# A change to a kernel

A Trainium2 kernel in raw Bass. Each change is traced through the code before it is run; then its result is given, and at the end why.

## The inputs

From the reference program:

~~~python
D_MODEL = 2048
BATCH = 1
SEQ = 256
DEPTH = 1
N_MIXERS = 3
CHUNK = 128
A_WIDTH = D_MODEL
A_HEADS = 8
A_HEAD_DIM = A_WIDTH // A_HEADS
B_WIDTH = D_MODEL
B_GROUPS = 4
B_GROUP_DIM = B_WIDTH // B_GROUPS
POOL_WINDOWS = (2, 4, 8, 16)
C_WIDTH = D_MODEL
CONV_WIDTH = 31
N_EXPERTS = 16
N_GROUPS = 4
EXPERTS_PER_GROUP = N_EXPERTS // N_GROUPS
TOP_K = 2
D_EXPERT = D_MODEL // 2
EXPERT_BLOCK = 128
RMS_EPS = 1e-6
LN_EPS = 1e-5
kernel_name = 'hybrid_gmlp_pool_conformer_grouped_moe'
_drawn_inputs = setup_inputs
def setup_inputs(seed: int = 0) -> dict:
    key = jax.random.key(seed)
    ks = iter(jax.random.split(key, 32))
    nrm = lambda shape, scale: jax.random.normal(next(ks), shape, jnp.float32) * scale
    na, nb, nc = (len(range(m, DEPTH, N_MIXERS)) for m in range(N_MIXERS))
    out_scale = (2.0 * DEPTH) ** -0.5
    return {
        'x': nrm((BATCH, SEQ, D_MODEL), 1.0),
        'norm_mix_g': 1.0 + nrm((DEPTH, D_MODEL), 0.05),
        'norm_ffn_g': 1.0 + nrm((DEPTH, D_MODEL), 0.05),
        'final_g': 1.0 + nrm((D_MODEL,), 0.05),
        'a_w_in': nrm((na, D_MODEL, 2 * A_WIDTH), D_MODEL ** -0.5),
        'a_v_gain': 1.0 + nrm((na, A_WIDTH), 0.05),
        'a_w_s': nrm((na, A_HEADS, CHUNK, CHUNK), 0.5 * CHUNK ** -0.5),
        'a_b_s': 1.0 + nrm((na, A_HEADS, CHUNK), 0.1),
        'a_w_out': nrm((na, A_WIDTH, D_MODEL), A_WIDTH ** -0.5 * out_scale),
        'b_w_in': nrm((nb, D_MODEL, B_WIDTH), D_MODEL ** -0.5),
        'b_w_grp': nrm((nb, B_GROUPS, B_GROUP_DIM, B_GROUP_DIM), B_GROUP_DIM ** -0.5),
        'b_b_grp': nrm((nb, B_GROUPS, B_GROUP_DIM), 0.02),
        'b_scale': 1.0 + nrm((nb, B_WIDTH), 0.1),
        'b_w_out': nrm((nb, B_WIDTH, D_MODEL), B_WIDTH ** -0.5 * out_scale),
        'c_w_in': nrm((nc, D_MODEL, 2 * C_WIDTH), D_MODEL ** -0.5),
        'c_dw_w': nrm((nc, CONV_WIDTH, C_WIDTH), CONV_WIDTH ** -0.5),
        'c_dw_b': nrm((nc, C_WIDTH), 0.02),
        'c_ln_g': 1.0 + nrm((nc, C_WIDTH), 0.05),
        'c_ln_b': nrm((nc, C_WIDTH), 0.02),
        'c_w_out': nrm((nc, C_WIDTH, D_MODEL), C_WIDTH ** -0.5 * out_scale),
        'router_w': nrm((D_MODEL, N_EXPERTS), D_MODEL ** -0.5),
        'router_b': nrm((N_EXPERTS,), 0.01),
        'moe_w_gate': nrm((DEPTH, N_EXPERTS, D_MODEL, D_EXPERT), D_MODEL ** -0.5),
        'moe_w_up': nrm((DEPTH, N_EXPERTS, D_MODEL, D_EXPERT), D_MODEL ** -0.5),
        'moe_w_down': nrm((DEPTH, N_EXPERTS, D_EXPERT, D_MODEL), D_EXPERT ** -0.5 * out_scale),
    }
def setup_inputs(seed=0):
    import zlib
    import numpy as np
    out = dict(_drawn_inputs(seed))
    spreads = {}
    factors = {}
    for name, (base, spread) in spreads.items():
        noise = np.random.default_rng([zlib.crc32(name.encode()), seed]).standard_normal(out[name].shape)
        drawn = base * np.exp(spread * noise) if base else spread * noise
        out[name] = __import__('jax').numpy.asarray(drawn.astype(out[name].dtype))
    for name, factor in factors.items():
        out[name] = (out[name] * factor).astype(out[name].dtype)
    return out
~~~

## The kernel

This version passes the check below. Parts that the changes do not touch are left out, as marked.

~~~python
import concourse.bass as bass
from concourse import mybir
from contextlib import ExitStack
def hybrid_trunk_kernel(nc, x_in, norm_mix_g, norm_ffn_g, final_g, a_w_in, a_v_gain, a_w_s, a_b_s,
                        a_w_out, router_w, router_b, w_gate, w_up, w_down, out):
    f32, f32r, bf16, i32 = mybir.dt.float32, mybir.dt.float32r, mybir.dt.bfloat16, mybir.dt.int32
    ALU = mybir.AluOpType
    ACT = mybir.ActivationFunctionType
    AX = mybir.AxisListType
    P = 128
    SEQ, D = x_in.shape[1], x_in.shape[2]
    NB = SEQ // P
    KD = D // P
    HEADS, CHUNK = a_w_s.shape[1], a_w_s.shape[2]
    HD = D // HEADS
    E, F = w_gate.shape[1], w_gate.shape[3]
    GROUPS = 4
    PER_GROUP = E // GROUPS
    TOK = 64
    BANK = 512
    PIECE = 1024
    RING = 13
    SLOTS = 18
    PIECE_UNITS = KD // 2
    PIECES_IN, PIECES_OUT = 2 * D // PIECE, D // PIECE
    PIECES = PIECES_IN + PIECES_OUT
    V_PARTS = (SEQ // P) * (D // BANK)
    REUSE = 12
    ITEM_UNITS = 24
    STEPS = 16
    KF = F // P
    MORE = 8
    MAX_ITEMS = E + MORE
    RMS_EPS = 1e-6
    BIG = 1e30
    TINY = 1.2e-38
    QUAD = 32
    SET_OF = [0, 1, 0, 1, 1, 0]
    FAR = 1024.0
    with ExitStack() as ctx:
        def sb(name, shape, dt=f32, at=ctx):
            return at.enter_context(nc.sbuf_tensor(name, shape, dt))
        def sem(name):
            return ctx.enter_context(nc.semaphore(name))
        ring = sb("ring", [P, RING, 2048])
        gain_bc = ring[:, RING - 1, :]
        x = sb("x", [P, NB, D])
        ident = sb("ident", [P, P])
        vec_cols = sb("vec_cols", [P, 2 * KD + HEADS])
# ... lines 50 to 58 left out
        act_hi = sb("act_hi", [P, KD, SEQ], f32r, at=mix)
# ... lines 60 to 65 left out
        xg_t = scratch[:, 1024:2048].rearrange("p (b k n) -> p b k n", b=2, k=2)
        vec_raw = scratch[0:2 * KD + HEADS, 2048:2176]
        mix.close()
        routing = ExitStack()
        h2_t = sb("h2_t", [P, KD, SEQ], at=routing)
        routing.close()
        x_row = sb("x_row", [P, 2, BANK])
        xg = sb("xg", [P, KD, TOK])
        sil = sb("sil", [P, BANK])
        hid = sb("hid", [P, BANK])
        hid_t = sb("hid_t", [P, 4, 2 * TOK])
        quarter = sb("quarter", [P, SEQ])
        place = sb("place", [P, NB, 2 * TOK])
        acc = sb("acc", [P, NB, D])
        before = sb("before", [P, P], bf16)
        ones = sb("ones", [P, P], bf16)
        ones_row = sb("ones_row", [P, E])
        q_i = sb("q_i", [P, MORE], i32)
        q_idx = sb("q_idx", [P, MORE, 1])
        fold = sb("fold", [P, E])
        rwg = sb("rwg", [P, KD, QUAD])
        tok_of = sb("tok_of", [P, 2 * TOK])
        tok_i = sb("tok_i", [P, 2 * TOK], i32)
        e_idx = sb("e_idx", [P, 1, E])
        e_i = sb("e_i", [P, E], i32)
        later_i = sb("later_i", [P, PER_GROUP, PER_GROUP], i32)
        wins_from = sb("wins_from", [P, 1, PER_GROUP, PER_GROUP])
        y = sb("y", [P, 2, BANK])
        back = sb("back", [P, SEQ])
        pick = sb("pick", [P, NB, TOK])
        expd = sb("expd", [P, NB, E])
        sel = sb("sel", [P, NB * GROUPS, PER_GROUP])
        red = sb("red", [P, NB, 8])
        diff = sb("diff", [P, NB * GROUPS, PER_GROUP, PER_GROUP])
        beaten = sb("beaten", [P, NB * GROUPS, PER_GROUP])
# ... lines 101 to 104 left out
        gpick = sb("gpick", [P, NB * GROUPS, 1])
        assigned = sb("assigned", [P, NB, E], bf16)
        wsel = sb("wsel", [P, NB, E])
        extra = sb("extra", [P, 1, E])
        upto = sb("upto", [P, 1, E])
        start = sb("start", [P, 1, E])
        qa = sb("qa", [P, MORE, E])
        qsel = sb("qsel", [P, MORE, E])
        qoff = sb("qoff", [P, MORE, E])
        qt = sb("qt", [P, MORE, E])
        rank_of = sb("rank_of", [P, NB, MAX_ITEMS + 2])
        weight_of = sb("weight_of", [P, NB, MAX_ITEMS + 2])
        more_slots = sb("more_slots", [P, SLOTS - RING, 2048])
        ids_f = sb("ids_f", [P, MAX_ITEMS])
        item_expert = sb("item_expert", [P, MAX_ITEMS], i32)
        last_index = sb("last_index", [P, 1], i32)
        bank = [ctx.enter_context(nc.psum_tensor(f"bank{b}", [P, BANK], f32)) for b in range(8)]
        x_loaded = [sem(f"x_loaded{b}") for b in range(4)]
        vecs_loaded = sem("vecs_loaded")
# ... lines 124 to 148 left out
        mixed = sem("mixed")
# ... lines 150 to 154 left out
        consts_ready = sem("consts_ready")
# ... lines 156 to 158 left out
        quarters_done = sem("quarters_done")
# ... lines 160 to 166 left out
        row_a_ready = sem("row_a_ready")
        row_b_ready = sem("row_b_ready")
        row_transposed = sem("row_transposed")
# ... lines 170 to 172 left out
        place_ready = sem("place_ready")
        gathered = sem("gathered")
        xg_ready = sem("xg_ready")
# ... lines 176 to 183 left out
        back_ready = sem("back_ready")
# ... lines 185 to 195 left out
        def slot_of(unit):
            if unit >= SLOTS:
                unit -= REUSE
            return unit + PIECE_UNITS if unit < RING - PIECE_UNITS else unit - (RING - PIECE_UNITS) if unit < RING else unit
        def shared(unit):
            return SLOTS - REUSE <= unit < ITEM_UNITS - REUSE or unit >= SLOTS
        def slot(s):
            return ring[:, s, :] if s < RING else more_slots[:, s - RING, :]
        final_gain = slot(slot_of(0))
        def unit_count(i, unit):
            mixer = PIECES if slot_of(unit) < PIECE_UNITS else 0
            return i * (32 if shared(unit) else 16) + 16 * (mixer + (2 if unit >= SLOTS else 1))
        def step_of(unit):
            return unit // 2 if unit < 2 * PIECE_UNITS else unit - PIECE_UNITS
        block = ctx.enter_context(nc.Block())
        @block.sync
        def _(sp):
            sp.dma_start(vec_raw[0:KD, :], norm_mix_g[0].rearrange("(k p) -> k p", p=P)).then_inc(vecs_loaded, 16)
            sp.dma_start(vec_raw[KD:2 * KD, :], norm_ffn_g[0].rearrange("(k p) -> k p", p=P)).then_inc(vecs_loaded, 16)
            sp.dma_start(vec_raw[2 * KD:2 * KD + HEADS, :], a_b_s[0]).then_inc(vecs_loaded, 16)
            def load_x(c):
                cols = slice(c * BANK, (c + 1) * BANK)
                sp.dma_start(x[:, :, cols], x_v[:, :, cols]).then_inc(x_loaded[c], 16)
            load_x(0)
            for p in range(PIECES):
                for j in range(PIECE_UNITS):
                    if p >= 1:
                        sp.wait_ge(tile_split, KD * (p - 1) + 2 * j + 2)
                    if p < PIECES_IN:
                        c = ((p + 2) % PIECES_IN) * PIECE
# ... lines 226 to 233 left out
            def load_unit(expert, unit):
                dst = slot(slot_of(unit))
                if unit < 2 * PIECE_UNITS:
                    m, w = unit // 2, (gate_v, up_v)[unit % 2]
                    src = w[:, expert, 2 * m:2 * m + 2, :]
                    dst = dst.rearrange("p (k c) -> p k c", k=2)
                    if not isinstance(expert, int):
                        dst = dst.unsqueeze(1)
                else:
                    src = down_v[:, expert, unit - 2 * PIECE_UNITS, :]
                    if not isinstance(expert, int):
                        dst = dst.unsqueeze(1)
                sp.dma_start(dst, src).then_inc(unit_loaded[slot_of(unit)], 16)
            def load_next(i, expert, units):
                for unit in units:
                    if unit >= SLOTS:
                        sp.wait_ge(step_done, i * STEPS + (step_of(unit - REUSE) + 1))
                    elif shared(unit):
                        sp.wait_ge(step_done, i * STEPS + (step_of(unit + REUSE) + 1 - STEPS))
                    else:
                        sp.wait_ge(step_done, i * STEPS + (step_of(unit) + 1 - STEPS))
                    load_unit(expert, unit)
            for unit in range(SLOTS):
                if unit >= RING:
                    sp.wait_ge(tile_used, KD * PIECES)
                elif unit >= RING - PIECE_UNITS:
                    sp.wait_ge(tile_split, KD * (PIECES - 1) + 2 * slot_of(unit) + 2)
                elif slot_of(unit) == RING - 1:
                    sp.wait_ge(v_ready, V_PARTS)
                load_unit(0, unit)
            load_next(1, 1, range(SLOTS - REUSE))
# ... lines 265 to 270 left out
            load_next(2, 2, range(SLOTS - REUSE, ITEM_UNITS))
            sp.wait_ge(tables_ready, 1)
            last_item = sp.value_load(last_index[0:1, 0:1], min_val=E - 1, max_val=MAX_ITEMS - 1)
            with sp.Fori(3, last_item + 1) as i:
# ... lines 275 to 278 left out
            for n in range(2 * NB):
                b, c = n // 2, n % 2 * PIECE
                sp.wait_ge(out_ready, n + 1)
                sp.dma_start(out_v[:, b, c:c + PIECE], acc[:, b, c:c + PIECE]).then_inc(stored, 16)
            sp.wait_ge(stored, 16 * 2 * NB)
        @block.gpsimd
        def _(pool):
            nc.gpsimd.memset(ident[:, :], 0.0).then_inc(pool_step, 1)
            nc.gpsimd.memset(eps[:, :], RMS_EPS).then_inc(pool_step, 1)
            pool.wait_ge(pool_step, 2)
            nc.gpsimd.affine_select(out=ident[:, :], in_=ident[:, :], compare_op=ALU.not_equal, fill=1.0,
                                    base=0, pattern=[[-1, P]], channel_multiplier=1).then_inc(ident_ready, 1)
            pool.wait_ge(ws_loaded, 16)
            nc.gpsimd.affine_select(out=ws_raw, in_=ws_raw, compare_op=ALU.is_ge, fill=0.0, base=0,
                                    pattern=[[0, HEADS], [-1, CHUNK]], channel_multiplier=1).then_inc(ws_masked, 1)
            pool.wait_ge(mixed, HEADS)
            nc.gpsimd.memset(rwg[:, :, :], 0.0).then_inc(consts_ready, 1)
            nc.gpsimd.memset(ones[:, :], 1.0).then_inc(pool_step, 1)
            nc.gpsimd.memset(ones_row[:, :], 1.0).then_inc(pool_step, 1)
            nc.gpsimd.memset(before[:, :], 1.0).then_inc(pool_step, 1)
            nc.gpsimd.iota(tok_i[:, :], pattern=[[0, 2], [1, TOK]], base=0, channel_multiplier=0).then_inc(pool_step, 1)
            nc.gpsimd.iota(e_i[:, :], pattern=[[1, E]], base=0, channel_multiplier=0).then_inc(pool_step, 1)
            nc.gpsimd.iota(later_i[:, :, :], pattern=[[-1, PER_GROUP], [1, PER_GROUP]], base=0,
                           channel_multiplier=0).then_inc(pool_step, 1)
            nc.gpsimd.iota(q_i[:, :], pattern=[[1, MORE]], base=0, channel_multiplier=0).then_inc(pool_step, 1)
            pool.wait_ge(pool_step, 9)
            nc.gpsimd.affine_select(out=before[:, :], in_=before[:, :], compare_op=ALU.is_gt, fill=0.0, base=0,
                                    pattern=[[1, P]], channel_multiplier=-1).then_inc(pool_step, 1)
            pool.wait_ge(pool_step, 10)
            nc.gpsimd.affine_select(out=before[:, :], in_=before[:, :], compare_op=ALU.not_equal, fill=FAR, base=0,
                                    pattern=[[1, P]], channel_multiplier=-1).then_inc(consts_ready, 1)
            nc.gpsimd.tensor_copy(tok_of[:, :], tok_i[:, :]).then_inc(consts_ready, 1)
            nc.gpsimd.tensor_copy(e_idx[:, 0, :], e_i[:, :]).then_inc(consts_ready, 1)
            nc.gpsimd.tensor_scalar(wins_from[:, 0, :, :], later_i[:, :, :], 0.0, -TINY, ALU.is_lt, ALU.mult)\
              .then_inc(consts_ready, 1)
            nc.gpsimd.tensor_copy(q_idx[:, :, 0], q_i[:, :]).then_inc(consts_ready, 1)
            pool.wait_ge(tile_used, KD * PIECES)
            nc.gpsimd.memset(rank_of[:, :, :], -FAR).then_inc(consts_ready, 1)
            nc.gpsimd.memset(weight_of[:, :, :], 0.0).then_inc(consts_ready, 1)
            nc.gpsimd.memset(y[:, :, :], 0.0).then_inc(y_ready, 1)
            nc.gpsimd.memset(back[:, :], 0.0).then_inc(back_ready, 1)
        @block.scalar
        def _(act):
            act.wait_ge(vecs_transposed, 1)
            nc.scalar.copy(vec_cols[:, :], bank[0][:, 0:2 * KD + HEADS]).then_inc(vecs_ready, 1)
            for g in range(KD // 2):
                act.wait_ge(x_scaled, g + 1)
                nc.scalar.copy(act_hi[:, 2 * g:2 * g + 2, :], xg_t[:, g % 2, :, :]).then_inc(act_hi_ready, 1)
                if g == 2:
                    act.dma_start(ws_raw, a_w_s[0].rearrange("h t s -> t h s")).then_inc(ws_loaded, 16)
                    act.dma_start(gain_bc[:, :], a_v_gain.to_broadcast([P, D])).then_inc(gain_loaded, 16)
                    act.dma_start(rw[:, :, :], router_w.rearrange("(k p) e -> p k e", p=P)).then_inc(router_loaded, 16)
                    act.dma_start(rb[:, 0, :], router_b.rearrange("(a e) -> a e", a=1).to_broadcast([P, E]))\
# ... lines 332 to 343 left out
            def gelu_piece(p):
                half, c0 = p // 2, p % 2 * PIECE
                act.wait_ge(tile_used, KD * (p + 1))
                for c in range(2):
                    for b in range(NB):
                        last = nc.scalar.activation(z[:, half, b, c0 + c * BANK:c0 + (c + 1) * BANK],
                                                    bank[4 * (p % 2) + 2 * c + b][:, :], ACT.Gelu_apprx_tanh,
                                                    scale=rinv[:, b:b + 1])
                        last.then_inc(z_ready, 1)
# ... lines 353 to 363 left out
            def high_halves(heads):
                for h in heads:
                    act.wait_ge(gated_t, h + 1)
                    nc.scalar.copy(act_hi[:, 2 * h:2 * h + 2, :].rearrange("p k n -> p (k n)"), bank[h % 4][:, :])\
                      .then_inc(act_hi_ready, 1)
# ... lines 369 to 371 left out
            def h2_by_features(half):
                for g in range(4 * half, 4 * half + 4):
                    act.wait_ge(h2_transposed, g + 1)
                    nc.scalar.copy(h2_t[:, 2 * g:2 * g + 2, :].rearrange("p k n -> p (k n)"), bank[4 + g % 4][:, :])\
                      .then_inc(h2_t_ready, 1)
# ... lines 377 to 383 left out
            nc.scalar.activation(root[:, 4:6], ss[:, 6:8], ACT.Sqrt, bias=eps[:, 0:1], scale=1.0 / D)\
              .then_inc(roots_done, 1)
            act.wait_ge(quarters_done, 1)
            nc.scalar.copy(quarter[:, :], bank[0][:, 0:SEQ]).then_inc(quarter_ready, 1)
            act.wait_ge(shift_ready, 1)
            for b in range(NB):
                nc.scalar.activation(expd[:, b, :], bank[1][:, b * E:(b + 1) * E], ACT.Exp, scale=rinv[:, 4 + b:5 + b],
                                     bias=red[:, b, 1:2], accum_out=red[:, b, 2:3]).then_inc(exp_done, 1)
            act.wait_ge(gathered, 1)
            nc.scalar.copy(x_row[:, 0, :], bank[6][:, :]).then_inc(row_a_ready, 1)
            for b in range(NB):
                nc.scalar.copy(acc[:, b, :], x[:, b, :]).then_inc(acc_set, 1)
            act.wait_ge(count_ready, 1)
            last_item = act.value_load(last_index[0:1, 0:1], min_val=E - 1, max_val=MAX_ITEMS - 1)
            def item(i, last=False):
                act.wait_ge(place_transposed, i + 1)
                nc.scalar.copy(back[:, :], bank[5][:, 0:SEQ]).then_inc(back_ready, 1)
                if not last:
                    act.wait_ge(gathered, i * 2 + 3)
                    nc.scalar.copy(x_row[:, 0, :], bank[6][:, :]).then_inc(row_a_ready, 1)
                act.wait_ge(step_done, i * STEPS + STEPS // 2)
                nc.scalar.activation(sil[TOK:P, :], bank[0][0:TOK, :], ACT.Silu).then_inc(sil_ready, 1)
                nc.scalar.activation(sil[0:TOK, :], bank[1][TOK:P, :], ACT.Silu).then_inc(sil_ready, 1)
                act.wait_ge(hid_transposed, i + 1)
                nc.scalar.copy(hid_t[:, :, :].rearrange("p f t -> p (f t)"), bank[4][:, :]).then_inc(hid_t_ready, 1)
                act.wait_ge(step_done, i * STEPS + STEPS)
                if last:
                    nc.scalar.copy(y[:, 0, :], bank[2][:, :]).then_inc(y_ready, 1)
                else:
                    nc.scalar.copy(y[:, 0, :], bank[2][:, :])
                    nc.scalar.copy(y[:, 1, :], bank[3][:, :]).then_inc(y_ready, 1)
            with act.Fori(0, last_item) as i:
                item(i)
            item(last_item, last=True)
            nc.scalar.activation(eps[:, 1:2], eps[:, 0:1], ACT.Sqrt)
            for b, most in ((0, PIECE), (1, D - BANK)):
                act.wait_ge(acc_added, last_item * 8 + (8 + 4 * b + most // BANK))
                nc.scalar.activation(x[:, b, 0:most], acc[:, b, 0:most], ACT.Square,
                                     accum_out=ss[:, 4 + b:5 + b]).then_inc(sq_done, 1)
# ... lines 423 to 433 left out
        def _(dve):
            V = nc.vector
            links = [0]
            def link(ins):
                links[0] += 1
                ins.then_inc(chain, 1)
                dve.wait_ge(chain, links[0])
            def split_tile(piece, k, tiles_before=None):
                n = piece * KD + k
                slot = k // 2
                raw = ring[:, slot, (k % 2) * PIECE:(k % 2 + 1) * PIECE]
                if k % 2 == 0:
                    dve.wait_ge(unit_loaded[slot], piece * 16 + 16)
                if tiles_before is None or tiles_before + k >= 2:
                    dve.wait_ge(tile_used, n - 1)
                V.tensor_copy(w_hi[:, k % 2, :], raw).then_inc(hi_split, 1)
                dve.wait_ge(hi_split, n + 1)
                V.tensor_tensor(w_lo[:, k % 2, :], raw, w_hi[:, k % 2, :].bitcast(f32), ALU.subtract)\
                 .then_inc(tile_split, 1)
            dve.wait_ge(vecs_ready, 1)
            def scale_x(g):
                dve.wait_ge(x_transposed, g + 1)
                if g >= 2:
                    dve.wait_ge(act_ready, g - 1)
                gain = vec_cols[:, 2 * g:2 * g + 2].unsqueeze(2).to_broadcast([P, 2, SEQ])
                V.tensor_tensor(xg_t[:, g % 2, :, :], bank[4 + g % 4][:, :].rearrange("p (k n) -> p k n", k=2), gain,
                                ALU.mult).then_inc(x_scaled, 1)
            def low_half_of_x(g):
                dve.wait_ge(act_hi_ready, g + 1)
                V.tensor_tensor(act_lo[:, 2 * g:2 * g + 2, :], xg_t[:, g % 2, :, :],
                                act_hi[:, 2 * g:2 * g + 2, :].bitcast(f32), ALU.subtract).then_inc(act_ready, 1)
# ... lines 465 to 478 left out
            def scale_v(part):
                b, cols = part % NB, slice(part // NB * BANK, (part // NB + 1) * BANK)
                V.scalar_tensor_tensor(out=v[:, b, cols], in0=v[:, b, cols], scalar=rinv[:, 2 + b:3 + b],
                                       in1=gain_bc[:, cols], op0=ALU.mult, op1=ALU.mult).then_inc(v_ready, 1)
            def gate_head(h):
                dve.wait_ge(mixed, h + 1)
                for b in range(NB):
                    cols = slice(h * HD, (h + 1) * HD)
                    last = V.scalar_tensor_tensor(out=u[:, b, cols], in0=bank[h % 4][:, b * HD:(b + 1) * HD],
                                                  scalar=vec_cols[:, 2 * KD + h:2 * KD + h + 1],
                                                  in1=u[:, b, cols], op0=ALU.add, op1=ALU.mult)
                last.then_inc(gated, 1)
            def low_half(h):
                dve.wait_ge(act_hi_ready, KD // 2 + h + 1)
                V.tensor_tensor(act_lo[:, 2 * h:2 * h + 2, :].rearrange("p k n -> p (k n)"), bank[h % 4][:, :],
                                act_hi[:, 2 * h:2 * h + 2, :].rearrange("p k n -> p (k n)").bitcast(f32),
                                ALU.subtract).then_inc(act_ready, 1)
            def add_residual(piece, c):
                for b in range(NB):
                    at = (piece - PIECES_IN) * PIECE + c * BANK
                    V.tensor_tensor(x[:, b, at:at + BANK], x[:, b, at:at + BANK],
                                    bank[4 * SET_OF[piece] + 2 * c + b][:, :], ALU.add).then_inc(h2_ready, 1)
# ... lines 501 to 557 left out
            V.scalar_tensor_tensor(out=red[:, :, 1], in0=red[:, :, 0], scalar=-1.0, in1=rinv[:, 4:6],
                                   op0=ALU.mult, op1=ALU.mult).then_inc(shift_ready, 1)
            dve.wait_ge(exp_done, NB)
            link(V.reciprocal(red[:, :, 3:4], red[:, :, 2:3]))
            for b in range(NB):
                V.scalar_tensor_tensor(out=sel[:, b * GROUPS:(b + 1) * GROUPS, :].rearrange("p g k -> p (g k)"),
                                       in0=expd[:, b, :], scalar=red[:, b, 3:4], in1=rb[:, 0, :],
                                       op0=ALU.mult, op1=ALU.add).then_inc(chain, 1)
            links[0] += NB
            dve.wait_ge(chain, links[0])
# ... lines 568 to 583 left out
            V.scalar_tensor_tensor(out=assigned[:, :, :].rearrange("p b (g k) -> p (b g) k", g=GROUPS),
                                   in0=beaten[:, :, :], scalar=1.5,
                                   in1=gpick[:, :, :].to_broadcast([P, NB * GROUPS, PER_GROUP]),
                                   op0=ALU.is_lt, op1=ALU.mult).then_inc(assigned_ready, 1)
            dve.wait_ge(assigned_ready, 1)
            dve.wait_ge(ranks_done, 1)
            link(V.tensor_scalar(rank_of[:, :, 0:E], bank[2][:, 0:NB * E].rearrange("p (b e) -> p b e", b=NB),
                                 -FAR, None, ALU.add))
            for b in range(NB):
                last = V.tensor_scalar(pick[:, b, :], tok_of[:, 0:TOK], rank_of[:, b, 0:1], rinv[:, 4 + b:5 + b],
                                       ALU.is_equal, ALU.mult)
            last.then_inc(pick_ready, 1)
            def take_rows(n):
                dve.wait_ge(gathered, 2 * n)
                V.tensor_copy(x_row[:, 1, :], bank[7][:, :]).then_inc(row_b_ready, 1)
            def take_gathered(n):
                for g in range(2):
                    dve.wait_ge(row_transposed, 2 * n + (g - 1))
                    dst = xg[:, 8 * g:8 * g + 8, :].rearrange("p (h s) t -> p s h t", h=2)
                    gain = vec_cols[:, KD + 8 * g:KD + 8 * g + 8].rearrange("p (h s) -> p s h", h=2)
                    V.tensor_tensor(dst, bank[6 + g][:, :].rearrange("p (s h t) -> p s h t", s=4, h=2),
                                    gain.unsqueeze(3).to_broadcast([P, 4, 2, TOK]), ALU.mult)\
                     .then_inc(xg_ready, 1)
            count = bank[3][:, 0:E]
            link(V.tensor_scalar(extra[:, 0, :], count, TOK + 0.5, None, ALU.is_gt))
            for n in range(2, SEQ // TOK):
                link(V.scalar_tensor_tensor(out=extra[:, 0, :], in0=count, scalar=n * TOK + 0.5,
                                            in1=extra[:, 0, :], op0=ALU.is_gt, op1=ALU.add))
            link(V.tensor_tensor_scan(upto[:, 0, :], ones_row[:, :], extra[:, 0, :], 0.0, ALU.mult, ALU.add))
            V.tensor_scalar(last_index[:, :], upto[:, 0, E - 1:E], E - 1.0, None, ALU.add).then_inc(count_ready, 1)
            link(V.tensor_tensor(wsel[:, :, :], expd[:, :, :], assigned[:, :, :], ALU.mult))
            link(V.tensor_reduce(red[:, :, 4:5], wsel[:, :, :], AX.X, ALU.add))
            link(V.reciprocal(red[:, :, 5:6], red[:, :, 4:5]))
            link(V.tensor_tensor(weight_of[:, :, 0:E], wsel[:, :, :], red[:, :, 5:6].to_broadcast([P, NB, E]),
                                 ALU.mult))
            take_rows(1)
            take_gathered(1)
            link(V.tensor_tensor(start[:, 0, :], upto[:, 0, :], extra[:, 0, :], ALU.subtract))
            over = [P, MORE, E]
            q_wide = q_idx[:, :, :].to_broadcast(over)
            link(V.tensor_tensor(qa[:, :, :], upto[:, :, :].to_broadcast(over), q_wide, ALU.is_gt))
            link(V.tensor_tensor(qsel[:, :, :], start[:, :, :].to_broadcast(over), q_wide, ALU.is_le))
            link(V.tensor_tensor(qsel[:, :, :], qsel[:, :, :], qa[:, :, :], ALU.mult))
# ... lines 627 to 640 left out
            def add_back(scattered_before, parts=range(8)):
                for j in parts:
                    b, c = j // 4, j % 4
                    dve.wait_ge(scattered, scattered_before + (j + 1))
                    cols = slice(c * BANK, (c + 1) * BANK)
                    V.tensor_tensor(acc[:, b, cols], acc[:, b, cols], bank[5 + j % 3][:, :], ALU.add)\
                     .then_inc(acc_added, 1)
            dve.wait_ge(tables_ready, 1)
            last_item = dve.value_load(last_index[0:1, 0:1], min_val=E - 1, max_val=MAX_ITEMS - 1)
            dve.wait_ge(acc_set, NB)
            def item(i, last=False):
                for b in range(NB):
                    ins = V.tensor_scalar(place[:, b, :], tok_of[:, :], rank_of[:, b, bass.ds(i, 1)],
                                          weight_of[:, b, bass.ds(i, 1)], ALU.is_equal, ALU.mult)
                ins.then_inc(place_ready, 1)
                if not last:
                    for b in range(NB):
                        ins = V.tensor_scalar(pick[:, b, :], tok_of[:, 0:TOK], rank_of[:, b, bass.ds(i + 1, 1)],
                                              rinv[:, 4 + b:5 + b], ALU.is_equal, ALU.mult)
                    ins.then_inc(pick_ready, 1)
                add_back(i * 8)
                if not last:
                    take_rows(i + 2)
                dve.wait_ge(sil_ready, i * 2 + 1)
                V.tensor_tensor(hid[TOK:P, :], sil[TOK:P, :], bank[0][TOK:P, :], ALU.mult)
                dve.wait_ge(sil_ready, i * 2 + 2)
                V.tensor_tensor(hid[0:TOK, :], sil[0:TOK, :], bank[1][0:TOK, :], ALU.mult).then_inc(hid_ready, 1)
                if last:
                    dve.wait_ge(step_done, i * STEPS + STEPS)
                    V.tensor_copy(y[:, 1, :], bank[3][:, :]).then_inc(last_y_ready, 1)
                else:
                    take_gathered(i + 2)
            with dve.Fori(0, last_item) as i:
                item(i)
            item(last_item, last=True)
            def finish(b, c):
                cols = slice(c * PIECE, (c + 1) * PIECE)
                V.scalar_tensor_tensor(out=acc[:, b, cols], in0=acc[:, b, cols], scalar=rinv[:, b:b + 1],
                                       in1=final_gain[:, cols], op0=ALU.mult, op1=ALU.mult).then_inc(out_ready, 1)
            def take_root(b):
                dve.wait_ge(roots_done, 4 + b)
                V.reciprocal(rinv[:, b:b + 1], root[:, 4 + b:5 + b]).then_inc(rinv_ready, 1)
                dve.wait_ge(rinv_ready, 4 + b)
# ... lines 684 to 693 left out
        def _(pe):
            T = nc.tensor
            pe.wait_ge(ident_ready, 1)
            pe.wait_ge(vecs_loaded, 48)
            rows = 2 * KD + HEADS
            T.transpose(bank[0][:, 0:rows], vec_raw, ident[0:rows, 0:rows]).then_inc(vecs_transposed, 1)
            def transpose_pair(dst, src, g):
                for s in range(2):
                    for b in range(NB):
                        k = 2 * g + s
                        last = T.transpose(dst[:, s * SEQ + b * P:s * SEQ + (b + 1) * P],
                                           src[:, b, k * P:(k + 1) * P], ident[:, :])
                return last
# ... lines 707 to 710 left out
            def project_columns(bank_set, k, c, blocks=range(NB)):
                for b in blocks:
                    dst = bank[4 * bank_set + 2 * c + b][:, :]
                    hi, lo = (t[:, k, b * P:(b + 1) * P] for t in (act_hi, act_lo))
                    wh, wl = (t[:, k % 2, c * BANK:(c + 1) * BANK] for t in (w_hi, w_lo))
                    T.matmul(dst, hi, wh, start=(k == 0), stop=False)
                    T.matmul(dst, hi, wl, start=False, stop=False)
                    last = T.matmul(dst, lo, wh, start=False, stop=(k == KD - 1))
                return last
            def project_slab(bank_set, k):
                for c in range(2):
                    last = project_columns(bank_set, k, c)
                last.then_inc(tile_used, 1)
# ... lines 724 to 752 left out
            def mix_heads(heads):
                for h in heads:
                    for b in range(NB):
                        last = T.matmul(bank[h % 4][:, b * HD:(b + 1) * HD], ws_t[:, h, :],
                                        v[:, b, h * HD:(h + 1) * HD], start=True, stop=True)
                    last.then_inc(mixed, 1)
# ... lines 759 to 802 left out
            for k in range(KD):
# ... lines 804 to 806 left out
                last = T.matmul(bank[0][q * QUAD:(q + 1) * QUAD, 0:SEQ], rwg[:, k, :], h2_t[:, k, :],
                                start=(k < 4), stop=(k >= KD - 4), tile_position=(0, q * QUAD))
            last.then_inc(quarters_done, 1)
            pe.wait_ge(quarter_ready, 1)
            pe.wait_ge(rwg_ready, 2)
# ... lines 812 to 816 left out
            flat = assigned[:, :, :].rearrange("p b e -> p (b e)")
            T.matmul(bank[2][:, 0:NB * E], before[:, :], flat, start=True, stop=False)
            T.matmul(bank[2][:, E:2 * E], ones[:, :], assigned[:, 0, :], start=False, stop=True)
            for b in range(NB):
                last = T.matmul(bank[3][:, 0:E], ones[:, :], assigned[:, b, :], start=(b == 0), stop=(b == NB - 1))
            last.then_inc(ranks_done, 1)
            def gather():
                for jj in range(2):
                    for b in range(NB):
                        for h in range(2):
                            c = 2 * jj + h
                            last = T.matmul(bank[6 + jj][h * TOK:(h + 1) * TOK, :], pick[:, b, :],
                                            x[:, b, c * BANK:(c + 1) * BANK], start=(b == 0), stop=(b == NB - 1))
                    last.then_inc(gathered, 1)
            def transpose_rows(n):
                for jj in range(2):
                    pe.wait_ge((row_a_ready, row_b_ready)[jj], n)
                    for g in range(4):
                        last = T.transpose(bank[6 + jj][:, g * P:(g + 1) * P], x_row[:, jj, g * P:(g + 1) * P],
                                           ident[:, :])
                    last.then_inc(row_transposed, 1)
            def scatter(added_before, last=False):
                for j in range(8):
                    b, jj, h = j // 4, j % 4 // 2, j % 2
                    if last and j == 2:
                        pe.wait_ge(last_y_ready, 1)
                    if j >= 3:
                        pe.wait_ge(acc_added, added_before + (j - 2))
                    T.matmul(bank[5 + j % 3][:, :], back[h * TOK:(h + 1) * TOK, b * P:(b + 1) * P],
                             y[h * TOK:(h + 1) * TOK, jj, :], start=True, stop=True).then_inc(scattered, 1)
            pe.wait_ge(pick_ready, 1)
            gather()
            transpose_rows(1)
            pe.wait_ge(count_ready, 1)
            last_item = pe.value_load(last_index[0:1, 0:1], min_val=E - 1, max_val=MAX_ITEMS - 1)
            def item(i, last=False):
                for m in range(PIECE_UNITS):
                    if m == 0:
                        pe.wait_ge(xg_ready, i * 2 + 1)
                    for unit in (2 * m, 2 * m + 1):
                        pe.wait_ge(unit_loaded[slot_of(unit)], unit_count(i, unit))
                    for s in range(2):
                        for c in range(2):
                            for up in range(2):
                                at = TOK * ((up + c) % 2)
                                ins = T.matmul(bank[c][at:at + TOK, :], xg[:, 2 * m + s, :],
                                                slot(slot_of(2 * m + up))[:, s * F + c * BANK:s * F + (c + 1) * BANK],
                                                start=(m == 0 and s == 0), stop=(m == PIECE_UNITS - 1 and s == 1))
                    ins.then_inc(step_done, 1)
                    if m == 2:
                        pe.wait_ge(y_ready, i + 1)
                        pe.wait_ge(back_ready, i + 1)
                        pe.wait_ge(xg_ready, i * 2 + 2)
                        scatter(i * 8)
                    if m == 4:
                        pe.wait_ge(acc_added, i * 8 + 8)
                        pe.wait_ge(place_ready, i + 1)
                        for b in range(NB):
                            ins = T.transpose(bank[5][:, b * P:(b + 1) * P], place[:, b, :], ident[:, :])
                        ins.then_inc(place_transposed, 1)
                        if not last:
                            pe.wait_ge(pick_ready, i + 2)
                            gather()
                pe.wait_ge(hid_ready, i + 1)
                for f in range(4):
                    ins = T.transpose(bank[4][:, f * P:(f + 1) * P], hid[:, f * P:(f + 1) * P], ident[:, :])
                ins.then_inc(hid_transposed, 1)
                if not last:
                    transpose_rows(i + 2)
                pe.wait_ge(hid_t_ready, i + 1)
                for f in range(KF):
                    unit = 2 * PIECE_UNITS + f
                    pe.wait_ge(unit_loaded[slot_of(unit)], unit_count(i, unit))
                    hidden = hid_t[:, f % 4, TOK:P] if f < 4 else hid_t[:, f % 4, 0:TOK]
                    for c in range(4):
                        at = TOK * (c % 2)
                        ins = T.matmul(bank[2 + c // 2][at:at + TOK, :], hidden,
                                        slot(slot_of(unit))[:, c * BANK:(c + 1) * BANK],
                                        start=(f == 0), stop=(f == KF - 1))
                    ins.then_inc(step_done, 1)
            with pe.Fori(0, last_item) as i:
                item(i)
            item(last_item, last=True)
            pe.wait_ge(y_ready, last_item + 2)
            pe.wait_ge(back_ready, last_item + 2)
            scatter(last_item * 8 + 8, last=True)
_INS = ['x', 'norm_mix_g', 'norm_ffn_g', 'final_g', 'a_w_in', 'a_v_gain', 'a_w_s', 'a_b_s', 'a_w_out',
        'router_w', 'router_b', 'moe_w_gate', 'moe_w_up', 'moe_w_down']
def kernel(**inputs):
# ... lines 906 to 910 left out
    for name in _INS:
        a = np.ascontiguousarray(inputs[name])
        arrays[f"in_{name}"] = a
        args.append(nc.dram_tensor(f"in_{name}", a.shape, mybir.dt.from_np(a.dtype), kind="ExternalInput").ap())
    shape = inputs['x'].shape
    args.append(nc.dram_tensor("out", shape, mybir.dt.float32, kind="ExternalOutput").ap())
# ... lines 917 to 920 left out
~~~

## The check

Each version is built for the chip and then run in the instruction-level simulator with its race detector on. The run must end, and the outputs must be finite and agree with the reference within bounds. A version can fail by a data race, a semaphore race, a deadlock, NaN or inf, wrong values, a read of memory that it has not written, or a refusal by the build. The simulator fills memory that was never written with NaN and refuses most reads of bytes that still belong to an earlier tile.

## Change 1, to the kernel above

~~~diff
--- before.py
+++ after.py
@@ -20,7 +20,7 @@
     BANK = 512
     PIECE = 1024
     RING = 13
-    SLOTS = 18
+    SLOTS = 19
     PIECE_UNITS = KD // 2
     PIECES_IN, PIECES_OUT = 2 * D // PIECE, D // PIECE
     PIECES = PIECES_IN + PIECES_OUT
@@ -69,13 +69,17 @@
         routing = ExitStack()
         h2_t = sb("h2_t", [P, KD, SEQ], at=routing)
         routing.close()
-        x_row = sb("x_row", [P, 2, BANK])
-        xg = sb("xg", [P, KD, TOK])
+        last_slot = sb("last_slot", [P, 2048])
+        x_row = sb("x_row", [P, BANK])
         sil = sb("sil", [P, BANK])
-        hid = sb("hid", [P, BANK])
-        hid_t = sb("hid_t", [P, 4, 2 * TOK])
+        hid = sil
+        hid_t = sil[:, :].rearrange("p (f t) -> p f t", f=4)
         quarter = sb("quarter", [P, SEQ])
         place = sb("place", [P, NB, 2 * TOK])
+        qa = sb("qa", [P, MORE, E])
+        qsel = sb("qsel", [P, MORE, E])
+        qoff = sb("qoff", [P, MORE, E])
+        qt = sb("qt", [P, MORE, E])
         acc = sb("acc", [P, NB, D])
         before = sb("before", [P, P], bf16)
         ones = sb("ones", [P, P], bf16)
@@ -83,14 +87,15 @@
         q_i = sb("q_i", [P, MORE], i32)
         q_idx = sb("q_idx", [P, MORE, 1])
         fold = sb("fold", [P, E])
-        rwg = sb("rwg", [P, KD, QUAD])
         tok_of = sb("tok_of", [P, 2 * TOK])
         tok_i = sb("tok_i", [P, 2 * TOK], i32)
         e_idx = sb("e_idx", [P, 1, E])
         e_i = sb("e_i", [P, E], i32)
         later_i = sb("later_i", [P, PER_GROUP, PER_GROUP], i32)
         wins_from = sb("wins_from", [P, 1, PER_GROUP, PER_GROUP])
+        xg = sb("xg", [P, KD, TOK])
         y = sb("y", [P, 2, BANK])
+        rwg = y[:, 0, :].rearrange("p (k e) -> p k e", k=KD)
         back = sb("back", [P, SEQ])
         pick = sb("pick", [P, NB, TOK])
         expd = sb("expd", [P, NB, E])
@@ -108,13 +113,9 @@
         extra = sb("extra", [P, 1, E])
         upto = sb("upto", [P, 1, E])
         start = sb("start", [P, 1, E])
-        qa = sb("qa", [P, MORE, E])
-        qsel = sb("qsel", [P, MORE, E])
-        qoff = sb("qoff", [P, MORE, E])
-        qt = sb("qt", [P, MORE, E])
         rank_of = sb("rank_of", [P, NB, MAX_ITEMS + 2])
         weight_of = sb("weight_of", [P, NB, MAX_ITEMS + 2])
-        more_slots = sb("more_slots", [P, SLOTS - RING, 2048])
+        more_slots = sb("more_slots", [P, SLOTS - 1 - RING, 2048])
         ids_f = sb("ids_f", [P, MAX_ITEMS])
         item_expert = sb("item_expert", [P, MAX_ITEMS], i32)
         last_index = sb("last_index", [P, 1], i32)
@@ -200,7 +201,7 @@
         def shared(unit):
             return SLOTS - REUSE <= unit < ITEM_UNITS - REUSE or unit >= SLOTS
         def slot(s):
-            return ring[:, s, :] if s < RING else more_slots[:, s - RING, :]
+            return ring[:, s, :] if s < RING else more_slots[:, s - RING, :] if s < SLOTS - 1 else last_slot[:, :]
         final_gain = slot(slot_of(0))
         def unit_count(i, unit):
             mixer = PIECES if slot_of(unit) < PIECE_UNITS else 0
@@ -254,7 +255,9 @@
                         sp.wait_ge(step_done, i * STEPS + (step_of(unit) + 1 - STEPS))
                     load_unit(expert, unit)
             for unit in range(SLOTS):
-                if unit >= RING:
+                if unit == SLOTS - 1:
+                    sp.wait_ge(quarters_done, 1)
+                elif unit >= RING:
                     sp.wait_ge(tile_used, KD * PIECES)
                 elif unit >= RING - PIECE_UNITS:
                     sp.wait_ge(tile_split, KD * (PIECES - 1) + 2 * slot_of(unit) + 2)
@@ -315,8 +318,9 @@
             pool.wait_ge(tile_used, KD * PIECES)
             nc.gpsimd.memset(rank_of[:, :, :], -FAR).then_inc(consts_ready, 1)
             nc.gpsimd.memset(weight_of[:, :, :], 0.0).then_inc(consts_ready, 1)
+            nc.gpsimd.memset(back[:, :], 0.0).then_inc(back_ready, 1)
+            pool.wait_ge(quarters_done, 1)
             nc.gpsimd.memset(y[:, :, :], 0.0).then_inc(y_ready, 1)
-            nc.gpsimd.memset(back[:, :], 0.0).then_inc(back_ready, 1)
         @block.scalar
         def _(act):
             act.wait_ge(vecs_transposed, 1)
@@ -390,7 +394,7 @@
                 nc.scalar.activation(expd[:, b, :], bank[1][:, b * E:(b + 1) * E], ACT.Exp, scale=rinv[:, 4 + b:5 + b],
                                      bias=red[:, b, 1:2], accum_out=red[:, b, 2:3]).then_inc(exp_done, 1)
             act.wait_ge(gathered, 1)
-            nc.scalar.copy(x_row[:, 0, :], bank[6][:, :]).then_inc(row_a_ready, 1)
+            nc.scalar.copy(x_row[:, :], bank[6][:, :]).then_inc(row_a_ready, 1)
             for b in range(NB):
                 nc.scalar.copy(acc[:, b, :], x[:, b, :]).then_inc(acc_set, 1)
             act.wait_ge(count_ready, 1)
@@ -400,7 +404,7 @@
                 nc.scalar.copy(back[:, :], bank[5][:, 0:SEQ]).then_inc(back_ready, 1)
                 if not last:
                     act.wait_ge(gathered, i * 2 + 3)
-                    nc.scalar.copy(x_row[:, 0, :], bank[6][:, :]).then_inc(row_a_ready, 1)
+                    nc.scalar.copy(x_row[:, :], bank[6][:, :]).then_inc(row_a_ready, 1)
                 act.wait_ge(step_done, i * STEPS + STEPS // 2)
                 nc.scalar.activation(sil[TOK:P, :], bank[0][0:TOK, :], ACT.Silu).then_inc(sil_ready, 1)
                 nc.scalar.activation(sil[0:TOK, :], bank[1][TOK:P, :], ACT.Silu).then_inc(sil_ready, 1)
@@ -593,17 +597,12 @@
                 last = V.tensor_scalar(pick[:, b, :], tok_of[:, 0:TOK], rank_of[:, b, 0:1], rinv[:, 4 + b:5 + b],
                                        ALU.is_equal, ALU.mult)
             last.then_inc(pick_ready, 1)
-            def take_rows(n):
-                dve.wait_ge(gathered, 2 * n)
-                V.tensor_copy(x_row[:, 1, :], bank[7][:, :]).then_inc(row_b_ready, 1)
-            def take_gathered(n):
-                for g in range(2):
-                    dve.wait_ge(row_transposed, 2 * n + (g - 1))
-                    dst = xg[:, 8 * g:8 * g + 8, :].rearrange("p (h s) t -> p s h t", h=2)
-                    gain = vec_cols[:, KD + 8 * g:KD + 8 * g + 8].rearrange("p (h s) -> p s h", h=2)
-                    V.tensor_tensor(dst, bank[6 + g][:, :].rearrange("p (s h t) -> p s h t", s=4, h=2),
-                                    gain.unsqueeze(3).to_broadcast([P, 4, 2, TOK]), ALU.mult)\
-                     .then_inc(xg_ready, 1)
+            def take_half(n, g):
+                dve.wait_ge(row_transposed, 2 * n + (g + 1))
+                dst = xg[:, 8 * g:8 * g + 8, :].rearrange("p (h s) t -> p s h t", h=2)
+                gain = vec_cols[:, KD + 8 * g:KD + 8 * g + 8].rearrange("p (h s) -> p s h", h=2)
+                V.tensor_tensor(dst, bank[6 + g][:, :].rearrange("p (s h t) -> p s h t", s=4, h=2),
+                                gain.unsqueeze(3).to_broadcast([P, 4, 2, TOK]), ALU.mult).then_inc(xg_ready, 1)
             count = bank[3][:, 0:E]
             link(V.tensor_scalar(extra[:, 0, :], count, TOK + 0.5, None, ALU.is_gt))
             for n in range(2, SEQ // TOK):
@@ -616,8 +615,7 @@
             link(V.reciprocal(red[:, :, 5:6], red[:, :, 4:5]))
             link(V.tensor_tensor(weight_of[:, :, 0:E], wsel[:, :, :], red[:, :, 5:6].to_broadcast([P, NB, E]),
                                  ALU.mult))
-            take_rows(1)
-            take_gathered(1)
+            take_half(0, 0)
             link(V.tensor_tensor(start[:, 0, :], upto[:, 0, :], extra[:, 0, :], ALU.subtract))
             over = [P, MORE, E]
             q_wide = q_idx[:, :, :].to_broadcast(over)
@@ -649,18 +647,19 @@
             last_item = dve.value_load(last_index[0:1, 0:1], min_val=E - 1, max_val=MAX_ITEMS - 1)
             dve.wait_ge(acc_set, NB)
             def item(i, last=False):
-                for b in range(NB):
-                    ins = V.tensor_scalar(place[:, b, :], tok_of[:, :], rank_of[:, b, bass.ds(i, 1)],
-                                          weight_of[:, b, bass.ds(i, 1)], ALU.is_equal, ALU.mult)
-                ins.then_inc(place_ready, 1)
+                dve.wait_ge(gathered, i * 2 + 2)
+                V.tensor_copy(x_row[:, :], bank[7][:, :]).then_inc(row_b_ready, 1)
                 if not last:
                     for b in range(NB):
                         ins = V.tensor_scalar(pick[:, b, :], tok_of[:, 0:TOK], rank_of[:, b, bass.ds(i + 1, 1)],
                                               rinv[:, 4 + b:5 + b], ALU.is_equal, ALU.mult)
                     ins.then_inc(pick_ready, 1)
+                for b in range(NB):
+                    ins = V.tensor_scalar(place[:, b, :], tok_of[:, :], rank_of[:, b, bass.ds(i, 1)],
+                                          weight_of[:, b, bass.ds(i, 1)], ALU.is_equal, ALU.mult)
+                ins.then_inc(place_ready, 1)
+                take_half(i, 1)
                 add_back(i * 8)
-                if not last:
-                    take_rows(i + 2)
                 dve.wait_ge(sil_ready, i * 2 + 1)
                 V.tensor_tensor(hid[TOK:P, :], sil[TOK:P, :], bank[0][TOK:P, :], ALU.mult)
                 dve.wait_ge(sil_ready, i * 2 + 2)
@@ -669,7 +668,7 @@
                     dve.wait_ge(step_done, i * STEPS + STEPS)
                     V.tensor_copy(y[:, 1, :], bank[3][:, :]).then_inc(last_y_ready, 1)
                 else:
-                    take_gathered(i + 2)
+                    take_half(i + 1, 0)
             with dve.Fori(0, last_item) as i:
                 item(i)
             item(last_item, last=True)
@@ -820,21 +819,18 @@
             for b in range(NB):
                 last = T.matmul(bank[3][:, 0:E], ones[:, :], assigned[:, b, :], start=(b == 0), stop=(b == NB - 1))
             last.then_inc(ranks_done, 1)
-            def gather():
-                for jj in range(2):
-                    for b in range(NB):
-                        for h in range(2):
-                            c = 2 * jj + h
-                            last = T.matmul(bank[6 + jj][h * TOK:(h + 1) * TOK, :], pick[:, b, :],
-                                            x[:, b, c * BANK:(c + 1) * BANK], start=(b == 0), stop=(b == NB - 1))
-                    last.then_inc(gathered, 1)
-            def transpose_rows(n):
-                for jj in range(2):
-                    pe.wait_ge((row_a_ready, row_b_ready)[jj], n)
-                    for g in range(4):
-                        last = T.transpose(bank[6 + jj][:, g * P:(g + 1) * P], x_row[:, jj, g * P:(g + 1) * P],
-                                           ident[:, :])
-                    last.then_inc(row_transposed, 1)
+            def gather(jj):
+                for b in range(NB):
+                    for h in range(2):
+                        c = 2 * jj + h
+                        last = T.matmul(bank[6 + jj][h * TOK:(h + 1) * TOK, :], pick[:, b, :],
+                                        x[:, b, c * BANK:(c + 1) * BANK], start=(b == 0), stop=(b == NB - 1))
+                last.then_inc(gathered, 1)
+            def transpose_rows(n, jj):
+                pe.wait_ge((row_a_ready, row_b_ready)[jj], n + 1)
+                for g in range(4):
+                    last = T.transpose(bank[6 + jj][:, g * P:(g + 1) * P], x_row[:, g * P:(g + 1) * P], ident[:, :])
+                last.then_inc(row_transposed, 1)
             def scatter(added_before, last=False):
                 for j in range(8):
                     b, jj, h = j // 4, j % 4 // 2, j % 2
@@ -845,8 +841,8 @@
                     T.matmul(bank[5 + j % 3][:, :], back[h * TOK:(h + 1) * TOK, b * P:(b + 1) * P],
                              y[h * TOK:(h + 1) * TOK, jj, :], start=True, stop=True).then_inc(scattered, 1)
             pe.wait_ge(pick_ready, 1)
-            gather()
-            transpose_rows(1)
+            gather(0)
+            transpose_rows(0, 0)
             pe.wait_ge(count_ready, 1)
             last_item = pe.value_load(last_index[0:1, 0:1], min_val=E - 1, max_val=MAX_ITEMS - 1)
             def item(i, last=False):
@@ -863,6 +859,10 @@
                                                 slot(slot_of(2 * m + up))[:, s * F + c * BANK:s * F + (c + 1) * BANK],
                                                 start=(m == 0 and s == 0), stop=(m == PIECE_UNITS - 1 and s == 1))
                     ins.then_inc(step_done, 1)
+                    if m == 0:
+                        gather(1)
+                    if m == 1:
+                        transpose_rows(i, 1)
                     if m == 2:
                         pe.wait_ge(y_ready, i + 1)
                         pe.wait_ge(back_ready, i + 1)
@@ -876,13 +876,13 @@
                         ins.then_inc(place_transposed, 1)
                         if not last:
                             pe.wait_ge(pick_ready, i + 2)
-                            gather()
+                            gather(0)
                 pe.wait_ge(hid_ready, i + 1)
                 for f in range(4):
                     ins = T.transpose(bank[4][:, f * P:(f + 1) * P], hid[:, f * P:(f + 1) * P], ident[:, :])
                 ins.then_inc(hid_transposed, 1)
                 if not last:
-                    transpose_rows(i + 2)
+                    transpose_rows(i + 1, 0)
                 pe.wait_ge(hid_t_ready, i + 1)
                 for f in range(KF):
                     unit = 2 * PIECE_UNITS + f
~~~

### Trace

**Step 1. The diff, hunk by hunk.**
- `SLOTS` goes from 18 to 19.
- The group after `routing.close()` becomes `last_slot`, a one-row `x_row`, `sil` (with `hid` and `hid_t` as views of it), `quarter`, `place`, `qa`, `qsel`, `qoff`, `qt`.
- `rwg` loses its own buffer; `xg` moves after `wins_from`; `rwg` becomes `y[:, 0, :]`.
- The old `qa..qt` go, and `more_slots` stays at 5 slots.
- `slot()` maps 18 to `last_slot`, and its first load waits on `quarters_done`.
- Pool clears `back` before `y`, and clears `y` after `quarters_done`.
- ACT, DVE and PE split gather, row copy, transpose and `xg` into halves. Banks 6 and 7 and semaphores `gathered`, `row_a_ready`, `row_b_ready`, `row_transposed`, `xg_ready`, `pick_ready`, `place_ready` are touched.

**Step 2. Does the front group still cover exactly `h2_t`?** `h2_t` is 16*256*4 = 16384 bytes at offset 0 of the reused region. New group: 8192 + 2048 + 2048 + 1024 + 1024 + 4*512 = 16384. Old: 4096 + 4096 + 3*2048 + 1024 + 1024 = 16384. `acc` therefore starts at 16384 in both. `last_slot` overlays `h2_t` k = 0..7, and its load follows `quarters_done`, which is incremented by the last router matmul over `h2_t`. Closed as far as the printed readers go.

**Step 3. Total space.** After `acc` (to 32768), the old order ends `wins_from` at 36800, `y` at 40896, `back` at 41920, with 2048 of `qa..qt` later. The new order drops `rwg` (2048), adds `xg` (4096), and drops the late `qa..qt` (2048). Net growth is zero, so there is no space refusal.

**Step 4. Where does the new `rwg` lie?** Offsets from the region start: `before` 32768, `ones` 33024, `ones_row` 33280, `q_i` 33344, `q_idx` 33376, `fold` 33408 to 33472. Old `rwg` was 33472..35520, then `tok_of`, `tok_i`, `e_idx`, `e_i`, `later_i`, `wins_from` to 36800. New: `tok_of` 33472, ..., `wins_from` ends 34752, `xg` 34752..38848, `y` 38848..42944. Thus `rwg` is now 38848..40896.

**Step 5. What is at 38848 while the mixer runs?** Lines 50 to 58 and 60 to 65 are left out, so the map is bounded from visible uses. `z` is indexed `z[:, half, b, column]`: 2*2*2048*4 = 32768 bytes. `ws_t[:, h, :]` needs 8*128*4 = 4096. Together they are 36864, whichever comes first. `ws_t` is read until `mixed`, and `z` until its gated half is transposed. `act_hi`, declared at `mix` after line 58, takes 16384; `act_lo` has the same shape; `w_hi` and `w_lo` are 8192 each. The sum is 86016. The printed persistent buffers are 106496 + 16384 + 512 + 160 = 123552, making 209568 against about 212992 usable. Little unseen storage fits, so `scratch` must mostly be a view.

Does the old code agree with a boundary at 36864? Everything Pool writes directly after `pool.wait_ge(mixed, HEADS)` ended at 36800. `y`, `back`, `rank_of` and `weight_of`, all above it, waited for `tile_used, KD * PIECES`. The two agree to within 64 bytes. The exact declaration order is unseen, but 38848 falls in `act_hi` under this layout, at bytes 1984..4032 of it: the end of k = 1, then k = 2 and most of k = 3 (1024 bytes each).

**Step 6. Who orders the `rwg` clear against those bytes?** Pool has, unchanged, `pool.wait_ge(mixed, HEADS)` and then `nc.gpsimd.memset(rwg[:, :, :], 0.0)`. `mixed` = 8 says the spatial mixing matmuls are complete. ACT then, or partly before, runs `high_halves`, writing `act_hi[:, 2 * h:2 * h + 2, :]` for each head after `gated_t`. `bank[h % 4]` is used again at heads 4 to 7, so early heads, including h = 0 and 1 (k = 0..3), are converted around this time. PE reads `act_hi[:, k, ...]` in output pieces 4 and 5, up to `tile_used` = 96. Pool has no wait on `act_hi_ready` or `tile_used` before this memset. The engines are independent and only semaphores order them.

A clear landing after ACT's write would zero activations used by the output projection; without an ordering it is also an unordered pair of accesses. The old address lay in memory dead after `mixed`; the new one has lost that property. The added wait on `quarters_done` protects only the later `y` clear, not this earlier write.

**Step 7. Could another declaration order save it?** If `act_lo`, `w_hi` or `w_lo` lay at 38848, all three are likewise read in the output projection, so the conclusion stands. Only unseen dead storage of over 4 KiB before those arrays would move the boundary, and the space left in step 5 is under 3.4 KiB before the unseen small persistent buffers.

**Step 8. `y` clear against `rwg` reads.** The quarter matmuls read `rwg`, and `quarters_done` follows the last one. The clear waits for it. The second `rwg_ready` count has its writer in lines left out; `fold` is its likely object, and that is not used here.

**Step 9. `sil`, `hid`, `hid_t` sharing.** DVE updates `sil[TOK:P]` in place after `sil_ready` 2i+1 while ACT writes `sil[0:TOK]`: disjoint. PE reads `hid`, then `hid_transposed` = i+1 releases ACT's `hid_t` copy. Next trip's SiLU waits for `step_done` 16(i+1)+8, after all down matmuls reading `hid_t`. Ordered.

**Step 10. One `x_row`.** Trip 0: row A copied after `gathered` 1, transposed to `row_transposed` 1, PE then gathers half 1 to reach 2, DVE copies row B. TensorE completes in order, so the transpose has finished reading. Trip 0's row B transpose gives 2; ACT's next copy waits for `gathered` 3, issued at m = 4, later. Middle trip 5: counts 12 and 13, same shape. Last trip: no half-0 gather, `gathered` ends at 2*last_item+2, matching DVE's first wait. No cycle.

**Step 11. `xg`, `pick`, `place`.** `take_half(i, 1)` waits for `row_transposed` 2i+2 and raises `xg_ready` to 2i+2, awaited at m = 2, before k = 8 is needed at m = 4. `pick` is rewritten only after `gathered` 2i+2. `place` of trip i-1 was transposed at m = 4, before the `sil_ready` that DVE passed. These close.

**Step 12. Slot arithmetic.** With 19 slots, units 7..11 are shared and 19..23 reuse them; `unit_count` gives 16 then 32 for trip 0. Consistent; the semaphore list itself is left out.

**Step 13. Weighing.** The item-loop changes hold. The fault is the early `memset` of `rwg` at its new address, unordered with `act_hi` accesses. The race detector should meet this before any output comparison; corrupted values would be the second symptom. The forecast is a data race, with some doubt from the omitted declarations.

Verdict before the run: it fails with a data race (chance of passing: 12 in 100).

### Result

The version failed with a data race.

~~~text
RaceCondition: Single-core race (core 0)
WRITE(y) without proper synchronization with prior op READ(act_hi) which is PE instruction #857, but this WRITE is only synchronized with PE instructions through #841.
Prior Instruction I-2460 :  PE Matmult out=[dt.float32@bank5_set:[[512, 128], [1, 512]]] in=[dt.float32r@w_hi_set+1024:[[2048, 128], [1, 512]], dt.float32r@act_hi_set+384:[[4096, 128], [1, 128]]] start_tensor_calc=False stop_tensor_calc=False tile_size=(128, 128) tile_position=(0, 0) 
Current Instruction I-454 :  PL Memset wait:S[mixed]>=8 out=[dt.float32@y_set:[[1024, 128], [1, 512]]] mode=Const constant=0  update:S[consts_ready]++1
~~~

## Trying a fix

Step 6 found it: the Pool `memset` waiting on `mixed` >= 8 writes `rwg`, shown as `y`. Its wait reaches only PE #841, while matmul #857 still reads `act_hi`. `rwg` needs bytes dead after `mixed`; declaring `y` before `xg` likely supplies 34752..36800.

~~~diff
--- before.py
+++ after.py
@@ -94,7 +94,7 @@
         later_i = sb("later_i", [P, PER_GROUP, PER_GROUP], i32)
         wins_from = sb("wins_from", [P, 1, PER_GROUP, PER_GROUP])
-        xg = sb("xg", [P, KD, TOK])
         y = sb("y", [P, 2, BANK])
         rwg = y[:, 0, :].rearrange("p (k e) -> p k e", k=KD)
+        xg = sb("xg", [P, KD, TOK])
         back = sb("back", [P, SEQ])
         pick = sb("pick", [P, NB, TOK])
~~~

`rwg` now ends at 36800, exactly where the passing kernel's `wins_from` ended under the same wait on `mixed`. `y` and `xg` are both 4096 bytes, so the total and every later address stay. The whole clear of `y` still waits for `quarters_done`, and `xg` is first written after `row_transposed`. No count changes, so deadlock is unlikely. The remaining risk is a second race in left-out lines that the first one hid. Chance of passing: 85 in 100.

The patched version passed the check.

The pass bears out the cause and the cure: the `rwg` clear keeps its early place, with no wait added. Nothing of the change is given up, as `rwg` stays a view of `y` and only the order of `xg` and `y` differs. That the new bytes are dead after `mixed` rested on left-out declarations, hence the try's "likely". The patched version was not run on a chip.

## Why change 1 failed

A count of `mixed` orders Pool behind the spatial mixing matmuls, not behind later readers of `act_hi`. Formerly `rwg` lay below that buffer, at 33472..35520, and the clear of `y` waited for `tile_used`. On a chip zeros could replace activations not yet read, since engines run independently and synchronize only through semaphores (the Trainium skill, "Trainium Architecture — The Big Picture").

The trace in hindsight. Steps 4 to 6 decided it: the address, the unchanged `mixed` wait and the later reads of `act_hi`. Step 12 is false: "`unit_count` gives 16 then 32 for trip 0". Units 7..11 sit in slots 2..6, below `PIECE_UNITS`, so the six mixer pieces count and the values are 112 then 128. Step 7 is false in "over 4 KiB": moving `act_hi` past `rwg` takes 40896 - 36864 = 4032 bytes. The finding stands.

Step 5 inferred the start of `act_hi` from visible uses, since the declarations before it are left out; the message narrows it to 36800..37312, if that read is the first overlap, and the patched version, with `rwg` ending at 36800, agrees. Step 6's claim that early heads are converted around then remains unseen. No second fault showed.

To carry over. When a buffer becomes a view of another, or declarations in reused memory are reordered or resized, compute each moved buffer's new byte range and check that the waits before its first write cover every earlier user of those bytes.
